# A change to a kernel

A Trainium2 kernel in Tile for eight cores. Each change is traced through the code before it is run; then its result is given, and at the end why.

## The inputs

From the reference program:

~~~python
D_MODEL = 1024
BATCH = 1
SEQ = 512
DEPTH = 1
CHUNK = 64
N_MEM = 256
EPS = 1e-6
NEG_INF = -1e30
N_NORMS = 6
BRANCH_DIM = D_MODEL // 2
N_BRANCH = 3
HEAD_DIM = 64
A_Q_HEADS = BRANCH_DIM // HEAD_DIM
A_KV_HEADS = 2
A_GROUP = A_Q_HEADS // A_KV_HEADS
A_Q_DIM = A_Q_HEADS * HEAD_DIM
A_KV_DIM = A_KV_HEADS * HEAD_DIM
WINDOW = 128
WINDOW_CHUNKS = WINDOW // CHUNK
ATT_BLOCK = 128
SGU_CHUNK = 128
SGU_GROUPS = 4
SGU_DIM = BRANCH_DIM
SGU_GROUP_DIM = SGU_DIM // SGU_GROUPS
POOL_WINDOWS = (2, 4, 8, 16)
POOL_GROUPS = 4
POOL_DIM = BRANCH_DIM
POOL_GROUP_DIM = POOL_DIM // POOL_GROUPS
IN_SIZES = (A_Q_DIM, A_KV_DIM, A_KV_DIM, SGU_DIM, SGU_DIM, POOL_DIM, N_BRANCH * D_MODEL)
IN_DIM = A_Q_DIM + 2 * A_KV_DIM + 2 * SGU_DIM + POOL_DIM + N_BRANCH * D_MODEL
MEM_HEADS = 4
MEM_HEAD_DIM = 128
MEM_DIM = MEM_HEADS * MEM_HEAD_DIM
D_FF = 4 * D_MODEL
kernel_name = "hybrid_gated_parallel_streaming_trunk"
_drawn_inputs = setup_float32
def setup_float32(seed: int = 0) -> dict:
    key = jax.random.key(0)
    ks = jax.random.split(key, 20)
    f32 = jnp.float32
    def dense(k, shape, fan_in):
        return jax.random.normal(k, shape, f32) * (fan_in ** -0.5)
    return {
        "x": jax.random.normal(ks[0], (BATCH, SEQ, D_MODEL), f32),
        "mem": jax.random.normal(ks[1], (BATCH, N_MEM, D_MODEL), f32),
        "g_norm": 1.0 + 0.1 * jax.random.normal(ks[2], (DEPTH, N_NORMS, D_MODEL), f32),
        "g_mem": 1.0 + 0.1 * jax.random.normal(ks[3], (DEPTH, D_MODEL), f32),
        "w_in": dense(ks[4], (DEPTH, D_MODEL, IN_DIM), D_MODEL),
        "attn_sinks": 0.5 * jax.random.normal(ks[5], (DEPTH, A_Q_HEADS), f32),
        "w_spatial": dense(ks[6], (DEPTH, SGU_GROUPS, SGU_CHUNK, SGU_CHUNK), SGU_CHUNK),
        "b_spatial": 1.0 + 0.1 * jax.random.normal(ks[7], (DEPTH, SGU_GROUPS, SGU_CHUNK), f32),
        "g_sgu": 1.0 + 0.1 * jax.random.normal(ks[8], (DEPTH, SGU_DIM), f32),
        "w_pool": dense(ks[9], (DEPTH, POOL_GROUPS, POOL_GROUP_DIM, POOL_GROUP_DIM), POOL_GROUP_DIM),
        "pool_scale": 1.0 + 0.1 * jax.random.normal(ks[10], (DEPTH, POOL_DIM), f32),
        "w_branch": dense(ks[11], (DEPTH, N_BRANCH, BRANCH_DIM, D_MODEL), BRANCH_DIM),
        "w_out": dense(ks[12], (DEPTH, D_MODEL, D_MODEL), D_MODEL),
        "w_q_mem": dense(ks[13], (DEPTH, D_MODEL, MEM_DIM), D_MODEL),
        "w_kv_mem": dense(ks[14], (DEPTH, D_MODEL, 2 * MEM_DIM), D_MODEL),
        "w_o_mem": dense(ks[15], (DEPTH, MEM_DIM, D_MODEL), MEM_DIM),
        "w_up": dense(ks[16], (DEPTH, D_MODEL, D_FF), D_MODEL),
        "w_down": dense(ks[17], (DEPTH, D_FF, D_MODEL), D_FF),
    }
def setup_float32(seed=0):
    import zlib
    import numpy as np
    out = dict(_drawn_inputs(seed))
    spreads = {}
    factors = {'attn_sinks': 23.983}
    for name, (base, spread) in spreads.items():
        noise = np.random.default_rng([zlib.crc32(name.encode()), seed]).standard_normal(out[name].shape)
        drawn = base * np.exp(spread * noise) if base else spread * noise
        out[name] = __import__('jax').numpy.asarray(drawn.astype(out[name].dtype))
    for name, factor in factors.items():
        out[name] = (out[name] * factor).astype(out[name].dtype)
    return out
def setup_inputs():
    return {k: jnp.asarray(v).astype(jnp.bfloat16) for k, v in setup_float32(0).items()}
~~~

## The kernel

This version passes the check below.

~~~python
import concourse.bass as bass
from concourse import mybir
A8 = ("core_a", "core_b", "hbm")
A4 = ("core_a", "core_b")
BF = mybir.dt.bfloat16
F32R = mybir.dt.float32r
F32 = mybir.dt.float32
ACT = mybir.ActivationFunctionType
OP = mybir.AluOpType
AX = mybir.AxisListType
ENG = mybir.EngineType
G = [list(range(8))]
EPS = 1e-6
NEG = -1e30
def input_shard_spec():
    return {
        "attn_sinks": (None, A8),
        "w_spatial": (None, A4, None, None),
        "b_spatial": (None, A4, None),
        "g_sgu": (None, A8),
        "w_branch": (None, None, None, A8),
        "w_out": (None, A8, None),
        "w_kv_mem": (None, None, A8),
        "w_up": (None, None, A8),
        "w_down": (None, A8, None),
    }
def kernel(tc, ins, outs):
    nc = tc.nc
    with tc.sbuf_pool(name="sb", bufs=1) as sb, tc.sbuf_pool(name="wk", bufs=2) as wk, \
            tc.psum_pool(name="ps", bufs=5) as ps, tc.psum_pool(name="pt", bufs=2) as pt, \
            tc.psum_pool(name="pw", bufs=1) as pwp:
        xch = dict(
            sstA=sb.tile([128, 8, 4], F32, name="sstA", tag="sstA"),
            ycA=sb.tile([128, 8, 256], BF, name="ycA", tag="ycA"),
            ybA=sb.tile([128, 8, 256], BF, name="ybA", tag="ybA"),
            yaA=sb.tile([128, 8, 256], BF, name="yaA", tag="yaA"),
            kvA=sb.tile([128, 8, 256], BF, name="kvA", tag="kvA"),
            hfA0=sb.tile([128, 8, 128], BF, name="hfA0", tag="hfA0"),
            hfA2=sb.tile([128, 8, 128], BF, name="hfA2", tag="hfA2"),
            hfA1=sb.tile([128, 8, 256], BF, name="hfA1", tag="hfA1"),
            eA0=sb.tile([128, 8, 256], BF, name="eA0", tag="eA0"),
            eA1=sb.tile([128, 8, 256], BF, name="eA1", tag="eA1"),
            dA0=sb.tile([128, 8, 256], BF, name="dA0", tag="dA0"),
            dA1=sb.tile([128, 8, 128], BF, name="dA1", tag="dA1"),
            dA2=sb.tile([128, 8, 128], BF, name="dA2", tag="dA2"),
            oA=sb.tile([128, 8, 512], BF, name="oA", tag="oA"),
        )
        names = list(xch)
        with tc.collective(replica_groups=G, shared_outs=[t[:] for t in xch.values()], sems=len(names)) as cc:
            def exch(nm, src, **kw):
                dst, sem = xch[nm][:], cc.sems[names.index(nm)]
                inc = cc.remote_dma_broadcast_einops(dst, src, remote_sem=sem, **kw)
                cc.wait_inc(sem, inc, acquire=[dst])
            with tc.manual_schedule(engines={ENG.PE, ENG.Activation, ENG.DVE, ENG.Pool, ENG.SP}):
                body(tc, nc, ins, ins["x"][0], outs[0], sb, wk, ps, pt, pwp, xch, exch)
AG = "R p f -> S p R f"
def body(tc, nc, ins, x, out, sb, wk, ps, pt, pwp, xch, exch):
    te, ve, se, ge, sp = nc.tensor, nc.vector, nc.scalar, nc.gpsimd, nc.sync
    def T(shape, dt, name, tag=None):
        return sb.tile(shape, dt, name=name, tag=tag or name)
    def W(shape, dt, name, tag, bufs=None):
        return wk.tile(shape, dt, name=name, tag=tag, **({"bufs": bufs} if bufs else {}))
    def P(name, dt=F32, cols=512):
        return ps.tile([128, cols], dt, name=name, tag="mm")
    def PT(name, dt=BF, cols=1024):
        return pt.tile([128, cols], dt, name=name, tag="tr")
    def after(dma, inst):
        tc.add_manual_dep(dma.ins, inst.ins.name,
                          mybir.DependencyInfo(mybir.DependencyClass.Sync, mybir.DependencyReason.DATA), reason="pace")
        return dma
    xt = T([128, 4, 1024], BF, "xt", "b1")
    gv_in = T([128, 128], BF, "gv_in")
    se.dma_start(out=gv_in[0:48, :], in_=ins["g_norm"][0].rearrange("j (k p) -> (j k) p", p=128))
    for i in range(4):
        sp.dma_start(out=xt[:, i, :], in_=x[i * 128:(i + 1) * 128, :])
    psc_in = T([4, 128], BF, "psc_in")
    se.dma_start(out=psc_in[:], in_=ins["pool_scale"][0].rearrange("(g p) -> g p", p=128))
    gmem = T([128, 8], BF, "gmem")
    pid = sp.partition_id()
    kvh = pid // 4
    win_v = ins["w_in"][0].rearrange("(k p) c -> p k c", p=128)
    wsv = T([128, 8, 64], BF, "wsv")
    wqk = T([128, 8, 128], BF, "wqk")
    wvc = T([128, 8, 128], BF, "wvc")
    wsu = T([128, 8, 64], BF, "wsu")
    wg = T([128, 8, 384], BF, "wg", "b3")
    def load_in(dst, col, n=64):
        return sp.dma_start(out=dst, in_=win_v[:, :, bass.ds(col, n)])
    load_in(wsv[:], pid * 64 + 1280)
    load_in(wqk[:, :, 0:64], pid * 64)
    load_in(wqk[:, :, 64:128], kvh * 64 + 512)
    load_in(wsu[:], pid * 64 + 768)
    load_in(wvc[:, :, 0:64], kvh * 64 + 640)
    load_in(wvc[:, :, 64:128], pid * 64 + 1792)
    for n in (0, 2):
        load_in(wg[:, :, n * 128:(n + 1) * 128], pid * 128 + (2304 + 1024 * n), 128)
    wpl = T([128, 4, 128], BF, "wpl")
    sp.dma_start(out=wpl[:], in_=ins["w_pool"][0].rearrange("g c d -> c g d"))
    wb = ins["w_branch"][0]
    wb2 = T([128, 4, 128], BF, "wb2")
    sp.dma_start(out=wb2[:], in_=wb[2].rearrange("(g c) d -> c g d", c=128))
    se.preload_act_table_set("exp_and_others")
    ident_f = T([128, 128], F32, "ident_f")
    ge.memset(ident_f[:], 0.0)
    ge.affine_select(out=ident_f[:], in_=ident_f[:], compare_op=OP.not_equal, fill=1.0, base=0,
                     pattern=[[-1, 128]], channel_multiplier=1)
    dts = T([128, 128], F32, "dts")
    ge.iota(dts[:], pattern=[[1, 128]], base=0, channel_multiplier=-1, allow_small_or_imprecise_dtypes=True)
    tp1 = T([128, 128], F32, "tp1")
    ge.iota(tp1[:], pattern=[[1, 128]], base=1, channel_multiplier=0, allow_small_or_imprecise_dtypes=True)
    sink = T([128, 1], BF, "sink")
    ge.dma_start(out=sink[:], in_=ins["attn_sinks"][0].partition_broadcast(128))
    mask = T([128, 2, 256], BF, "mask")
    ge.memset(mask[:], 0.0)
    ge.memset(mask[0:64, :, 192:256], NEG)
    ge.memset(mask[64:128, 1, 0:64], NEG)
    ge.memset(mask[:, 0, 0:128], NEG)
    gsgu = T([128, 64], BF, "gsgu")
    ge.dma_start(out=gsgu[:], in_=ins["g_sgu"][0].partition_broadcast(128))
    wsp = T([128, 128], BF, "wsp")
    ge.dma_start(out=wsp[:], in_=ins["w_spatial"][0, 0])
    bsp = T([1, 128], BF, "bsp")
    ge.dma_start(out=bsp[:], in_=ins["b_spatial"][0])
    ge.dma_start(out=gmem[:], in_=ins["g_mem"][0].rearrange("(p k) -> p k", k=8))
    wz = T([128, 512], BF, "wz")
    ve.memset(wz[:], 0.5)
    pwm = [pwp.tile([128, 512], F32, name="pwm", tag="pwm")]
    def warm(n, cols=512):
        for _ in range(n):
            te.matmul(pwm[0][:, 0:cols], wz[:, 0:128], wz[:, 0:cols], start=True, stop=True)
    warm(5)
    ones_f = T([128, 128], F32, "ones_f")
    ve.memset(ones_f[:], 1.0)
    nhalf = T([128, 4], F32, "nhalf")
    ve.memset(nhalf[:], -0.5)
    epst = T([128, 1], F32, "epst")
    ve.memset(epst[:], EPS)
    ones = T([1, 64], BF, "ones")
    ve.memset(ones[:], 1.0)
    wtab = T([128, 4, 2], F32, "wtab")
    for gi in range(4):
        ve.memset(wtab[:, gi, 0:1], float(2 << gi))
        ve.memset(wtab[:, gi, 1:2], 1.0 / (2 << gi))
    wsel = T([128, 2], F32, "wsel")
    ident = T([128, 128], BF, "ident")
    ve.tensor_copy(ident[:], ident_f[:])
    gcol = T([128, 52], F32, "gcol")
    rtp = T([128, 128], F32, "rtp")
    ve.reciprocal(rtp[:], tp1[:])
    ones_r = T([128, 128], F32R, "ones_r")
    ve.tensor_copy(ones_r[:], ones_f[:])
    pairm = T([128, 128], F32, "pairm")
    ve.tensor_copy(pairm[:, 0:64], ident_f[:, 64:128])
    ve.tensor_add(pairm[:, 0:64], pairm[:, 0:64], ident_f[:, 0:64])
    ve.tensor_copy(pairm[:, 64:128], pairm[:, 0:64])
    def gc(j):
        return gcol[:, j * 8:j * 8 + 8]
    hT = T([128, 8, 512], BF, "hT", "b2")
    msx = T([128, 4], F32, "msx")
    rs = T([128, 4], F32, "rs")
    dg = T([128, 4, 128], F32R, "dg")
    rsB = T([128, 512], F32, "rsB")
    def sq(i):
        junk = W([128, 1024], BF, f"jx{i}", "junk")
        se.activation(junk[:], xt[:, i, :], ACT.Square, scale=1.0 / 32, accum_out=msx[:, i:i + 1])
    def xT(i):
        tp = PT(f"tpx{i}")
        for k in range(8):
            te.transpose(tp[:, k * 128:(k + 1) * 128], xt[:, i, k * 128:(k + 1) * 128], ident[:])
        return tp
    def xT3():
        tp, tpb = PT("tpx3"), P("tpx3b", BF, 1024)
        for k in (5, 6, 7, 0, 1, 2, 3, 4):
            te.transpose((tp if k < 5 else tpb)[:, k * 128:(k + 1) * 128], xt[:, 3, k * 128:(k + 1) * 128], ident[:])
        return tp, tpb
    def xev(i, tp, lo, hi):
        ve.tensor_tensor(out=hT[:, lo:hi, i * 128:(i + 1) * 128],
                         in0=tp[:, lo * 128:hi * 128].rearrange("p (k t) -> p k t", k=hi - lo),
                         in1=gc(0)[:, lo:hi].unsqueeze(2).broadcast_to([128, hi - lo, 128]), op=OP.mult)
    def row_factor(i):
        s2 = slice(i, i + 2)
        ge.tensor_scalar(out=msx[:, s2], in0=msx[:, s2], scalar1=EPS, scalar2=None, op0=OP.add)
        ge.tensor_tensor(out=rs[:, s2], in0=msx[:, s2], in1=nhalf[:, s2], op=OP.pow)
    def diag(eng, i):
        eng.tensor_scalar(out=dg[:, i, :], in0=ident_f[:], scalar1=rs[:, i:i + 1], scalar2=None, op0=OP.mult)
    def rsrow(i):
        te.matmul(prs[i // 2][:, 0:256], ones_r[:], dg[:, i:i + 2, :].rearrange("p i t -> p (i t)"), start=True, stop=True)
    def sv(i):
        for k in range(8):
            te.matmul(psv[:, i * 64:i * 64 + 64], hT[:, k, i * 128:(i + 1) * 128], wsv[:, k, :], start=k == 0, stop=k == 7)
    for i in range(4):
        if i == 0:
            tpg = PT("tpg")
            te.transpose(tpg[:, 0:48], gv_in[0:48, :], ident[0:48, 0:48])
            ve.tensor_copy(gcol[:, 0:48], tpg[:, 0:48])
        tp = xT(i) if i < 3 else xT3()
        sq(i)
        if i < 3:
            xev(i, tp, 0, 8)
        else:
            xev(i, tp[0], 0, 5)
            for k in range(5, 8):
                se.activation(hT[:, k, 384:512], tp[1][:, k * 128:(k + 1) * 128], ACT.Copy, scale=gcol[:, k:k + 1])
        if i == 1:
            row_factor(0)
            diag(ge, 0)
            diag(ge, 1)
    row_factor(2)
    bandE = T([128, 128], BF, "bandE")
    bandD = T([128, 128], BF, "bandD")
    bandF = T([128, 128], BF, "bandF")
    tri = T([128, 128], F32, "tri")
    wm = T([128, 1], F32, "wm")
    tmpc = T([128, 128], F32, "tmpc")
    ge.tensor_copy(wsel[:], wtab[:, bass.ds(ge.partition_id() // 2, 1), :])
    ge.tensor_scalar(out=tri[:], in0=dts[:], scalar1=0.0, scalar2=None, op0=OP.is_ge)
    tmpd = T([128, 128], F32, "tmpd")
    ge.tensor_scalar(out=tmpd[:], in0=dts[:], scalar1=wsel[:, 0:1], scalar2=None, op0=OP.is_lt)
    ge.tensor_mul(tri[:], tri[:], tmpd[:])
    ge.tensor_scalar(out=wm[:], in0=wsel[:, 0:1], scalar1=-128.0, scalar2=None, op0=OP.add)
    ge.tensor_scalar(out=tmpd[:], in0=tri[:], scalar1=wsel[:, 1:2], scalar2=None, op0=OP.mult)
    ge.tensor_sub(bandD[:], tmpd[:], ident_f[:])
    ge.tensor_scalar(out=bandE[:], in0=dts[:], scalar1=wm[:], scalar2=wsel[:, 1:2], op0=OP.is_lt, op1=OP.mult)
    ge.tensor_scalar(out=tmpc[:], in0=rtp[:], scalar1=wsel[:, 1:2], scalar2=None, op0=OP.max)
    ge.tensor_mul(tmpc[:], tmpc[:], tri[:])
    ge.tensor_sub(bandF[:], tmpc[:], ident_f[:])
    psv = P("psv")
    prs = [P(f"prs{h}") for h in range(2)]
    pqk = [P(f"pqk{h}") for h in range(2)]
    def qk(h):
        for k in range(8):
            te.matmul(pqk[h][:, 0:256], wqk[:, k, :], hT[:, k, h * 256:h * 256 + 256], start=k == 0, stop=k == 7)
    sv(0)
    sv(1)
    qk(0)
    rsrow(0)
    qk(1)
    diag(ve, 2)
    diag(ve, 3)
    rsrow(2)
    qT = T([64, 512], BF, "qT")
    kT = T([64, 512], BF, "kT")
    svf = T([128, 4, 64], F32, "svf")
    sv2 = T([128, 256], F32, "sv2")
    svv = svf[:].rearrange("p t c -> p (t c)")
    GC, GA = 0.7978845608028654, 0.044715 ** 0.5
    gv = T([128, 4, 64], F32, "gv")
    gvv = gv[:].rearrange("p t c -> p (t c)")
    gsq = T([128, 4, 64], F32, "gsq")
    sst = T([128, 4], F32, "sst")
    rs8 = T([128, 4], F32, "rs8")
    se.copy(qT[:, 0:256], pqk[0][0:64, 0:256])
    se.copy(rsB[:, 0:256], prs[0][:, 0:256])
    ve.tensor_scalar(out=rs8[:], in0=rs[:], scalar1=0.125, scalar2=None, op0=OP.mult)
    ve.tensor_mul(kT[:, 0:256], pqk[0][64:128, 0:256], rsB[64:128, 0:256])
    se.copy(qT[:, 256:512], pqk[1][0:64, 0:256])
    se.copy(rsB[:, 256:512], prs[1][:, 0:256])
    ve.tensor_mul(kT[:, 256:512], pqk[1][64:128, 0:256], rsB[64:128, 256:512])
    pss = [P(f"pss{i}") for i in range(2)]
    def scores(n):
        o = pss[n // 2][:, (n % 2) * 256:(n % 2) * 256 + 256]
        te.matmul(o, ident[:], mask[:, 0 if n == 0 else 1, :], start=True, stop=False)
        q = qT[:, n * 128:(n + 1) * 128]
        if n == 0:
            te.matmul(o[:, 128:256], q, kT[:, 0:128], start=False, stop=True)
        else:
            te.matmul(o, q, kT[:, (n - 1) * 128:(n + 1) * 128], start=False, stop=True)
    scores(0)
    scores(1)
    sv(2)
    sv(3)
    scores(2)
    scores(3)
    def sgu_gelu():
        ve.scalar_tensor_tensor(out=sv2[:], in0=sv2[:], scalar=1.0, in1=svv, op0=OP.add, op1=OP.mult)
        se.activation(sv2[:], sv2[:], ACT.Tanh, scale=GC)
    pvc = P("pvc")
    for tt in range(4):
        for k in range(8):
            te.matmul(pvc[:, tt * 128:(tt + 1) * 128], hT[:, k, tt * 128:(tt + 1) * 128], wvc[:, k, :], start=k == 0, stop=k == 7)
    nsink = T([128, 1], F32, "nsink")
    ve.tensor_scalar(out=nsink[:], in0=sink[:], scalar1=-1.0, scalar2=None, op0=OP.mult)
    sinkf = T([128, 1], F32, "sinkf")
    ve.tensor_copy(sinkf[:], sink[:])
    mx = T([128, 4], F32, "mx")
    negm = T([128, 4], F32, "negm")
    pa = T([128, 4, 256], BF, "pa")
    sm = T([128, 4], F32, "sm")
    es = T([128, 4], F32, "es")
    rden = T([128, 4], F32, "rden")
    def softmax_max(i):
        s2 = slice(2 * i, 2 * i + 2)
        ve.tensor_reduce(out=mx[:, s2], in_=pss[i][:].rearrange("p (n k) -> p n k", n=2), axis=AX.X, op=OP.max)
        ve.tensor_mul(mx[:, s2], mx[:, s2], rs8[:, s2])
        ve.tensor_scalar(out=negm[:, s2], in0=mx[:, s2], scalar1=-1.0, scalar2=nsink[:], op0=OP.mult, op1=OP.min)
    def softmax_exp(i):
        s2 = slice(2 * i, 2 * i + 2)
        for n in (2 * i, 2 * i + 1):
            se.activation(pa[:, n, :], pss[i][:, (n % 2) * 256:(n % 2) * 256 + 256], ACT.Exp,
                          scale=rs8[:, n:n + 1], bias=negm[:, n:n + 1], accum_out=sm[:, n:n + 1])
        se.activation(es[:, s2], negm[:, s2], ACT.Exp, bias=sinkf[:])
    gsh = T([128, 64], BF, "gsh")
    gvg = T([128, 4, 64], F32, "gvg")
    vc = T([128, 4, 128], BF, "vc")
    suf = T([128, 256], F32, "suf")
    su2 = T([128, 256], F32, "su2")
    uT2 = T([128, 256], F32, "uT2")
    paT = T([128, 4, 2, 128], BF, "paT")
    paTf = paT[:].rearrange("p n k q -> p (n k q)")
    tpa = [PT(f"tpa{i}") for i in range(2)]
    pv_ = P("pv")
    ya = T([128, 256], BF, "ya")
    def vc_evac(i):
        ve.tensor_tensor(out=vc[:, i:i + 2, :], in0=pvc[:, i * 128:(i + 2) * 128].rearrange("p (t c) -> p t c", t=2),
                         in1=rs[:, i:i + 2].unsqueeze(2).broadcast_to([128, 2, 128]), op=OP.mult)
    def softmax_scale(i):
        s2 = slice(2 * i, 2 * i + 2)
        ve.tensor_add(sm[:, s2], sm[:, s2], es[:, s2])
        ve.reciprocal(rden[:, s2], sm[:, s2])
        for n in (2 * i, 2 * i + 1):
            ve.tensor_scalar(out=pa[:, n, :], in0=pa[:, n, :], scalar1=rden[:, n:n + 1], scalar2=None, op0=OP.mult)
    def paT_mm(i):
        for n in (2 * i, 2 * i + 1):
            for kh in range(2):
                if n == 0 and kh == 0:
                    continue
                j = (n % 2) * 2 + kh
                te.transpose(tpa[i][:, j * 128:(j + 1) * 128], pa[:, n, kh * 128:(kh + 1) * 128], ident[:])
    def paT_evac(i):
        lo = 128 if i == 0 else 0
        return ve.tensor_copy(paTf[:, i * 512 + lo:i * 512 + 512], tpa[i][:, lo:512])
    def pvm(i):
        for n in (2 * i, 2 * i + 1):
            o = pv_[64 * i:64 * i + 64, (n % 2) * 128:(n % 2) * 128 + 128]
            if n:
                te.matmul(o, vc[:, n - 1, 0:64], paT[:, n, 0, :], start=True, stop=False)
            te.matmul(o, vc[:, n, 0:64], paT[:, n, 1, :], start=n == 0, stop=True)
    gth = T([128, 3, 512], F32, "gth")
    gate = T([128, 3, 512], BF, "gate")
    pgs = {}
    def gate_mm(n, lo=0, hi=8):
        if n not in pgs:
            pgs[n] = P(f"pg{n}")
        for k in range(lo, hi):
            te.matmul(pgs[n][:], wg[:, k, n * 128:(n + 1) * 128], hT[:, k, :], start=k == 0, stop=k == 7)
    def gate_act(n):
        ve.tensor_mul(gth[:, n, :], pgs[n][:], rsB[:])
        se.activation(gate[:, n, :], gth[:, n, :], ACT.Tanh, scale=0.5)
    wspT = T([128, 128], BF, "wspT")
    rsg = T([128, 4], F32, "rsg")
    rsg2 = T([128, 4], F32, "rsg2")
    vn = T([128, 4, 64], BF, "vn")
    def warm_gate(lo, hi):
        if 0 not in pgs:
            pgs[0] = pwp.tile([128, 512], F32, name="pg0", tag="pwm")
        gate_mm(0, lo, hi)
    def pool_mm():
        for n in range(4):
            o = pp[64 * (n // 2):64 * (n // 2) + 64, (n % 2) * 128:(n % 2) * 128 + 128]
            te.matmul(o, vc[:, n, 64:128], (bandF if n == 0 else bandD)[:], start=True, stop=n == 0)
            if n:
                te.matmul(o, vc[:, n - 1, 64:128], bandE[:], start=False, stop=True)
    wbd = T([128, 2, 8, 128], BF, "wbd")
    load_in(wg[:, :, 128:256], pid * 128 + (2304 + 1024), 128)
    sp.dma_start(out=wbd[0:64], in_=wb[0:2].rearrange("b (r c) d -> c b r d", c=64))
    mt_ = T([128, 2, 1024], BF, "mt")
    sp.dma_start(out=mt_[:], in_=ins["mem"][0].rearrange("(i p) c -> p i c", p=128))
    wkv = T([128, 8, 128], BF, "wkv")
    sp.dma_start(out=wkv[:], in_=ins["w_kv_mem"][0].rearrange("(p k) c -> p k c", k=8))
    softmax_max(0)
    softmax_exp(0)
    ve.tensor_tensor(out=svf[:], in0=psv[:, 0:256].rearrange("p (t c) -> p t c", t=4),
                     in1=rs[:].unsqueeze(2).broadcast_to([128, 4, 64]), op=OP.mult)
    se.activation(sv2[:], svv, ACT.Square, scale=GA)
    softmax_max(1)
    softmax_exp(1)
    sgu_gelu()
    softmax_scale(0)
    warm_gate(0, 2)
    paT_mm(0)
    vc_evac(0)
    ve.scalar_tensor_tensor(out=gvv, in0=sv2[:], scalar=1.0, in1=svv, op0=OP.add, op1=OP.mult)
    se.activation(gsq[:], gv[:], ACT.Square)
    ge.tensor_scalar(out=gsh[:], in0=gsgu[:], scalar1=0.5, scalar2=None, op0=OP.mult)
    ge.tensor_mul(gvg[:], gv[:], gsh[:].unsqueeze(1).broadcast_to([128, 4, 64]))
    paT_evac(0)
    for tt in (2, 3):
        se.activation(vc[:, tt, :], pvc[:, tt * 128:(tt + 1) * 128], ACT.Copy, scale=rs[:, tt:tt + 1])
    softmax_scale(1)
    sst_ev = ve.tensor_reduce(out=sst[:], in_=gsq[:], axis=AX.X, op=OP.add)
    exch("sstA", sst[:], repeat=AG)
    sstA = xch["sstA"]
    ge.tensor_copy(wbd[64:128], wbd[0:64])
    psu = P("psu")
    for k in range(8):
        for th in range(2):
            te.matmul(psu[64 * th:64 * th + 64, 0:256], wsu[:, k, :], hT[:, k, th * 256:th * 256 + 256],
                      start=k == 0, stop=k == 7)
    warm_gate(2, 4)
    pvm(0)
    paT_mm(1)
    tps = PT("tps")
    te.transpose(tps[:, 0:128], wsp[:], ident[:])
    te.transpose(tps[:, 128:132], psc_in[:], ident[0:4, 0:4])
    for th in range(2):
        hp = slice(64 * th, 64 * th + 64)
        if th == 1:
            paT_evac(1)
        ve.tensor_mul(suf[hp, :], psu[hp, 0:256], rsB[hp, th * 256:th * 256 + 256])
    se.activation(su2[:], suf[:], ACT.Square, scale=GA)
    pp = P("pp")
    pool_mm()
    warm_gate(4, 6)
    pvm(1)
    yc = T([128, 256], BF, "yc")
    se.copy(yc[:], pp[:, 0:256])
    ya_ev = se.copy(ya[:], pv_[:, 0:256])
    exch("yaA", ya[:], repeat=AG)
    yaA = xch["yaA"]
    exch("ycA", yc[:], repeat=AG)
    ycA = xch["ycA"]
    ve.tensor_copy(wspT[:], tps[:, 0:128])
    ve.tensor_copy(gcol[:, 48:52], tps[:, 128:132])
    ve.memset(wspT[64:128, 0:64], 0.0)
    ve.scalar_tensor_tensor(out=su2[:], in0=su2[:], scalar=1.0, in1=suf[:], op0=OP.add, op1=OP.mult)
    se.activation(su2[:], su2[:], ACT.Tanh, scale=GC)
    ve.tensor_reduce(out=rsg[:], in_=sstA[:].rearrange("p r f -> p f r"), axis=AX.X, op=OP.add)
    ve.tensor_scalar(out=rsg[:], in0=rsg[:], scalar1=0.25 / 512, scalar2=EPS, op0=OP.mult, op1=OP.add)
    ge.tensor_tensor(out=rsg2[:], in0=rsg[:], in1=nhalf[:], op=OP.pow)
    ge.tensor_mul(wb2[:], wb2[:], gcol[:, 48:52].unsqueeze(2).broadcast_to([128, 4, 128]))
    warm_gate(6, 8)
    gate_act(0)
    pwm[0] = pwp.tile([128, 512], F32, name="pwm2", tag="pwm")
    wos = T([128, 1024], BF, "wos")
    after(sp.dma_start(out=wos[:], in_=ins["w_out"][0]), ya_ev)
    xr = T([128, 512], BF, "xr")
    for h in range(2):
        sp.dma_start(out=xr[64 * h:64 * h + 64, :], in_=x[bass.ds(pid * 64, 64), h * 512:(h + 1) * 512])
    gb = [T([128, 512], BF, f"gb{j}") for j in range(3)]
    def load_gb(j):
        for h in range(2):
            sp.dma_start(out=gb[j][64 * h:64 * h + 64, :],
                         in_=ins["g_norm"][0, 2 * j + 1, h * 512:(h + 1) * 512].partition_broadcast(64))
    load_gb(0)
    tpw = PT("tpw")
    for g in range(4):
        te.transpose(tpw[:, g * 128:(g + 1) * 128], wpl[:, g, :], ident[:])
    gate_mm(2)
    wplT = T([128, 4, 2, 2, 64], BF, "wplT")
    for cp in range(2):
        se.copy(wplT[:, :, :, cp, :], tpw[:, 0:512].rearrange("p (g r c) -> p g r c", g=4, r=2))
    ve.tensor_mul(vn[:], gvg[:], rsg2[:].unsqueeze(2).broadcast_to([128, 4, 64]))
    ve.scalar_tensor_tensor(out=uT2[:], in0=su2[:], scalar=1.0, in1=suf[:], op0=OP.add, op1=OP.mult)
    gate_act(2)
    psp = P("psp")
    for th in range(2):
        o = psp[64 * th:64 * th + 64, 0:256]
        te.matmul(o.rearrange("p (n j) -> p n j", n=2), ones[:], bsp[:].unsqueeze(1).broadcast_to([1, 2, 128]), start=True, stop=False)
        for n in range(2):
            te.matmul(o[:, n * 128:n * 128 + 128], vn[:, 2 * th + n, :], wspT[:], start=False, stop=n == 1)
    yb = T([128, 256], BF, "yb")
    yb_ev = ve.scalar_tensor_tensor(out=yb[:], in0=psp[:, 0:256], scalar=0.5, in1=uT2[:], op0=OP.mult, op1=OP.mult)
    exch("ybA", yb[:], repeat=AG)
    ybA = xch["ybA"]
    wq = T([128, 8, 512], BF, "wq", "b1")
    wq_ld = sp.dma_start(out=wq[:], in_=ins["w_q_mem"][0].rearrange("(k p) c -> p k c", p=128))
    wom = T([128, 4, 1024], BF, "wom")
    after(wq_ld, yb_ev)
    sp.dma_start(out=wom[:], in_=ins["w_o_mem"][0].rearrange("(k p) c -> p k c", p=128))
    load_gb(1)
    mg = [T([128, 512], BF, f"mg{i}") for i in range(3)]
    mgb = T([128, 4, 8, 16], BF, "mgb")
    def branch(b, yA, w, last=False):
        pb = [P(f"pb{b}{th}") for th in range(2)]
        for R in range(8):
            for th in range(2):
                hp = slice(64 * th, 64 * th + 64)
                te.matmul(pb[th][:, 0:256], w[hp, R, :], yA[hp, R, :], start=R == 0, stop=R == 7)
        for th in range(2):
            sl = slice(th * 256, th * 256 + 256)
            ve.scalar_tensor_tensor(out=mg[b][:, sl], in0=gate[:, b, sl], scalar=1.0, in1=pb[th][:, 0:256],
                                    op0=OP.add, op1=OP.mult)
            if last:
                ve.tensor_tensor(out=mgb[:, :, 4 * th:4 * th + 4].rearrange("p q s j -> p s q j"),
                                 in0=mg[b][:, sl].rearrange("p (s q j) -> p s q j", s=4, q=4),
                                 in1=mg[2][:, sl].rearrange("p (s q j) -> p s q j", s=4, q=4), op=OP.add)
    branch(0, yaA, wbd[:, 0])
    wpb = T([128, 8, 128], BF, "wpb")
    for hf in range(2):
        pw = P(f"pw{hf}")
        for q in range(4):
            R = hf * 4 + q
            te.matmul(pw[:, q * 128:(q + 1) * 128], wplT[:, R // 2, R % 2, :, :].rearrange("p a c -> p (a c)"),
                      wb2[:, R // 2, :], start=True, stop=True)
        se.copy(wpb[:, hf * 4:hf * 4 + 4, :].rearrange("p r d -> p (r d)"), pw[:])
    gate_mm(1)
    gate_act(1)
    branch(2, ycA, wpb)
    ve.tensor_add(mg[2][:], mg[0][:], mg[2][:])
    se.preload_act_table_set("natural_log_exp_and_others")
    branch(1, ybA, wbd[:, 1], last=True)
    def partial_out(nm, terms, dst, scale, widths):
        dn = T([128, 8 * 512], BF, f"dn{nm}", "b3")
        c0 = 0
        for c, wd in enumerate(widths):
            d = dn[:, 8 * c0:8 * (c0 + wd)].rearrange("p (h q f) -> p h q f", h=2, q=4)
            for q0 in (0, 2):
                pds = [P(f"pd{nm}{c}{q}") for q in (q0, q0 + 1)]
                for m, (l, w) in enumerate(terms):
                    for q, pd in zip((q0, q0 + 1), pds):
                        for h in range(2):
                            te.matmul(pd[:, h * wd:h * wd + wd], l(q), w[:, h * 512 + c0:h * 512 + c0 + wd],
                                      start=m == 0 and h == 0, stop=m == len(terms) - 1 and h == 1)
                src = [pd[:, 0:2 * wd].rearrange("p (h f) -> p h f", h=2) for pd in pds]
                ve.tensor_scalar(out=d[:, :, q0, :], in0=src[0], scalar1=scale, scalar2=None, op0=OP.mult)
                se.activation(d[:, :, q0 + 1, :], src[1], ACT.Copy, scale=scale)
            exch(f"{dst}{c}", d.rearrange("p h q f -> p (h q) f"), rearrange="R (S j) q f -> S (q j) R f")
            c0 += wd
    def sum_parts(nm, dst, widths):
        pz = P(nm)
        c0 = 0
        for c, wd in enumerate(widths):
            for R in range(8):
                te.matmul(pz[:, c0:c0 + wd], ident[:], xch[f"{dst}{c}"][:, R, :], start=R == 0, stop=R == 7)
            c0 += wd
        return pz
    partial_out("y", [(lambda q: mgb[:, q].rearrange("p s j -> p (s j)"), wos)], "eA", 0.5, (256, 256))
    def exp_ln(r, src, bias):
        se.activation(r, src, ACT.Ln, scale=1.0 / 1024, bias=bias)
        se.activation(r, r, ACT.Exp, scale=-0.5)
    def sums(nm, cols, n):
        pr = P(f"pr{nm}")
        te.matmul(pr[:, 0:n], pairm[:], cols, start=True, stop=True)
        return pr
    def square_sum(nm, src, acc):
        junk = W([128, 512], BF, f"j{nm}", "junk5")
        se.activation(junk[:], src, ACT.Square, accum_out=acc)
    xs_ = T([128, 1], F32, "xs_")
    xx = T([128, 1], F32, "xx")
    square_sum("xr", xr[:], xs_[:])
    pxx = sums("xx", xs_[:], 1)
    ve.tensor_copy(xx[:], pxx[:, 0:1])
    msm = T([128, 2], F32, "msm")
    rsm = T([128, 2], F32, "rsm")
    mT = T([128, 8, 256], BF, "mT")
    dgm = T([128, 2, 128], F32R, "dgm")
    for i in range(2):
        tp = PT(f"tpm{i}")
        mv = mt_[:, i, :].rearrange("t (p k) -> t k p", k=8)
        for k in range(8):
            te.transpose(tp[:, k * 128:(k + 1) * 128], mv[:, k, :], ident[:])
        ve.tensor_tensor(out=mT[:, :, i * 128:(i + 1) * 128], in0=tp[:].rearrange("p (k t) -> p k t", k=8),
                         in1=gmem[:].unsqueeze(2).broadcast_to([128, 8, 128]), op=OP.mult)
        junk = W([128, 1024], BF, f"jm{i}", "junk")
        se.activation(junk[:], mt_[:, i, :], ACT.Square, scale=1.0 / 32, accum_out=msm[:, i:i + 1])
    ge.tensor_scalar(out=msm[:], in0=msm[:], scalar1=EPS, scalar2=None, op0=OP.add)
    ge.tensor_tensor(out=rsm[:], in0=msm[:], in1=nhalf[:, 0:2], op=OP.pow)
    y1 = sum_parts("y1", "eA", (256, 256))
    def rowproj(nm, lhs, w, nk):
        o = P(nm)
        for k in range(nk):
            for h in range(2):
                te.matmul(o[64 * h:64 * h + 64, :], lhs[:, k, :], w[:, k, h * 512:(h + 1) * 512],
                          start=k == 0, stop=k == nk - 1)
        return o
    def residual_norm(nm, y, g, xin, xx, xo, gj, dst, each=None, fill=0, mid=None, mid2=None):
        s = T([128, 3], F32, f"s{nm}")
        r = T([128, 2], F32, f"r{nm}")
        w = T([128, 4], F32, f"w{nm}")
        u = W([128, 512], F32, f"u{nm}", "rt")
        ju = W([128, 512], F32, f"ju{nm}", "ju")
        square_sum(f"{nm}0", y, s[:, 0:1])
        ve.tensor_scalar(out=w[:, 0:1], in0=xx, scalar1=1.0 / 1024, scalar2=EPS, op0=OP.mult, op1=OP.add)
        ve.tensor_scalar(out=w[:, 1:2], in0=xx, scalar1=-1.0, scalar2=None, op0=OP.mult)
        ve.tensor_mul(u[:], y, g[:])
        warm(2)
        p0 = sums(f"{nm}0", s[:, 0:1], 1)
        if mid:
            mid()
        else:
            warm(3)
        square_sum(f"{nm}1", u[:], s[:, 1:2])
        ve.scalar_tensor_tensor(out=ju[:], in0=u[:], scalar=2.0, in1=xin[:], op0=OP.mult, op1=OP.mult, accum_out=s[:, 2:3])
        exp_ln(r[:, 0:1], p0[:, 0:1], epst[:])
        if mid2:
            se.copy(rsmB[:], pkv[:, 256:512])
        p1 = sums(f"{nm}1", s[:, 1:3], 2)
        warm(fill)
        tot = T([128, 2], F32, f"tot{nm}")
        ve.tensor_copy(tot[:], p1[:, 0:2])
        ve.scalar_tensor_tensor(out=w[:, 2:3], in0=tot[:, 0:1], scalar=r[:, 0:1], in1=tot[:, 1:2], op0=OP.mult, op1=OP.add)
        ve.scalar_tensor_tensor(out=w[:, 2:3], in0=w[:, 2:3], scalar=r[:, 0:1], in1=w[:, 1:2], op0=OP.mult, op1=OP.max)
        exp_ln(r[:, 1:2], w[:, 2:3], w[:, 0:1])
        if mid2:
            mid2()
        ve.scalar_tensor_tensor(out=xo[:], in0=u[:], scalar=r[:, 0:1], in1=xin[:], op0=OP.mult, op1=OP.add)
        hb = W([128, 512], BF, f"hb{nm}", "hb")
        ve.tensor_scalar(out=hb[:], in0=xo[:], scalar1=r[:, 1:2], scalar2=None, op0=OP.mult)
        tp = PT(f"tp{nm}")
        for j in range(4):
            te.transpose(tp[:, j * 128:(j + 1) * 128], hb[:, j * 128:(j + 1) * 128], ident[:])
        for h in range(2):
            ve.tensor_tensor(out=dst[:, 4 * h:4 * h + 4, :],
                             in0=tp[:, 0:512].rearrange("p (j h t) -> p h j t", j=4, h=2)[:, h],
                             in1=gc(gj)[:, 4 * h:4 * h + 4].unsqueeze(2).broadcast_to([128, 4, 64]), op=OP.mult)
            if each:
                each(h)
        ve.tensor_sub(w[:, 3:4], w[:, 2:3], w[:, 1:2])
        return w[:, 3:4]
    x1 = T([128, 512], F32, "x1")
    hmT = T([128, 8, 64], BF, "hmT")
    pkv = P("pkv")
    rsmB = T([128, 256], F32, "rsmB")
    kv = T([128, 256], BF, "kv")
    def kv_mm():
        for k in range(8):
            te.matmul(pkv[:, 0:256], wkv[:, k, :], mT[:, k, :], start=k == 0, stop=k == 7)
        for i in range(2):
            ge.tensor_scalar(out=dgm[:, i, :], in0=ident_f[:], scalar1=rsm[:, i:i + 1], scalar2=None, op0=OP.mult)
        te.matmul(pkv[:, 256:512], ones_r[:], dgm[:].rearrange("p i t -> p (i t)"), start=True, stop=True)
    def kv_out():
        nonlocal_ev.append(ve.tensor_mul(kv[:], pkv[:, 0:256], rsmB[:]))
    nonlocal_ev = []
    xx1 = residual_norm("a", y1[:], gb[0], xr, xx[:], x1, 2, hmT, fill=5, mid=kv_mm, mid2=kv_out)
    exch("kvA", kv[:], repeat=AG)
    kvA = xch["kvA"]
    wup = T([128, 8, 512], BF, "wup")
    wup_ld = sp.dma_start(out=wup[:], in_=ins["w_up"][0].rearrange("(k p) c -> p k c", p=128))
    after(wup_ld, nonlocal_ev[0])
    wdn = T([128, 4, 1024], BF, "wdn", "b2")
    sp.dma_start(out=wdn[:], in_=ins["w_down"][0].rearrange("(k p) c -> p k c", p=128))
    load_gb(2)
    pq = P("pq")
    for h in range(4):
        for k in range(8):
            te.matmul(pq[:, h * 64:(h + 1) * 64], wq[:, k, h * 128:(h + 1) * 128], hmT[:, k, :], start=k == 0, stop=k == 7)
    qm = T([128, 4, 64], BF, "qm")
    ve.tensor_copy(qm[:].rearrange("p h t -> p (h t)"), pq[:, 0:256])
    tpv = PT("tpv")
    for h in range(4):
        for m in range(2):
            j = h * 2 + m
            te.transpose(tpv[:, j * 128:(j + 1) * 128], kvA[:, 4 + h, m * 128:(m + 1) * 128], ident[:])
    vm = T([128, 4, 2, 128], BF, "vm")
    se.copy(vm[:].rearrange("p h m d -> p (h m d)"), tpv[:])
    pms = P("pms")
    for h in range(4):
        a, b = h // 2, h % 2
        te.matmul(pms[64 * a:64 * a + 64, b * 256:(b + 1) * 256], qm[:, h, :], kvA[:, h, :], start=True, stop=True)
    warm(5)
    mm = T([128, 2], F32, "mm_")
    sc = 128.0 ** -0.5
    ve.tensor_reduce(out=mm[:], in_=pms[:].rearrange("p (b m) -> p b m", b=2), axis=AX.X, op=OP.max)
    ve.tensor_scalar(out=mm[:], in0=mm[:], scalar1=-sc, scalar2=None, op0=OP.mult)
    pm = T([128, 2, 256], BF, "pm")
    sms = T([128, 2], F32, "sms")
    rds = T([128, 2], F32, "rds")
    for b in range(2):
        se.activation(pm[:, b, :], pms[:, b * 256:(b + 1) * 256], ACT.Exp, scale=sc, bias=mm[:, b:b + 1], accum_out=sms[:, b:b + 1])
    ve.reciprocal(rds[:], sms[:])
    for b in range(2):
        ve.tensor_scalar(out=pm[:, b, :], in0=pm[:, b, :], scalar1=rds[:, b:b + 1], scalar2=None, op0=OP.mult)
    tpm = PT("tpm")
    for b in range(2):
        for m in range(2):
            j = b * 2 + m
            te.transpose(tpm[:, j * 128:(j + 1) * 128], pm[:, b, m * 128:(m + 1) * 128], ident[:])
    pmT = T([128, 2, 2, 2, 64], BF, "pmT")
    ve.tensor_copy(pmT[:].rearrange("p b m a t -> p (b m a t)"), tpm[:, 0:512])
    po = P("po")
    for h in range(4):
        a, b = h // 2, h % 2
        for m in range(2):
            te.matmul(po[:, h * 64:(h + 1) * 64], vm[:, h, m, :], pmT[:, b, m, a, :], start=m == 0, stop=m == 1)
    oT = T([128, 4, 64], BF, "oT")
    ve.tensor_copy(oT[:].rearrange("p h t -> p (h t)"), po[:, 0:256])
    warm(1)
    ym = rowproj("ym", oT, wom, 4)
    x2 = T([128, 512], F32, "x2")
    hfm = T([128, 8, 64], BF, "hfm")
    HF = {0: (0, 2), 2: (2, 4), 1: (4, 8)}
    def hf_send(h):
        for p in ((0, 2), (1,))[h]:
            lo, hi = HF[p]
            exch(f"hfA{p}", hfm[:, lo:hi, :].rearrange("p k t -> p (k t)"), repeat=AG)
    residual_norm("c", ym[:], gb[1], x1, xx1, x2, 4, hfm,
                  hf_send, fill=5)
    warm(6)
    ht = T([128, 4, 4, 8, 16], BF, "ht")
    pu = [P(f"pu{m}") for m in range(4)]
    def up(m, p):
        lo, hi = HF[p]
        hfA = xch[f"hfA{p}"][:].rearrange("p r (k t) -> p r k t", k=hi - lo)
        for k in range(lo, hi):
            te.matmul(pu[m][:].rearrange("p (r t) -> p r t", r=8), wup[:, k, m * 128:(m + 1) * 128], hfA[:, :, k - lo, :],
                      start=k == 0, stop=k == 7)
    for p in (0, 2):
        for m in range(4):
            up(m, p)
    for m in range(4):
        up(m, 1)
        rl = W([128, 512], BF, f"rl{m}", "rl")
        se.activation(rl[:], pu[m][:], ACT.Relu)
        ve.tensor_mul(ht[:, m].rearrange("p q s j -> p s q j"), rl[:].rearrange("p (s q j) -> p s q j", s=8, q=4),
                      rl[:].rearrange("p (s q j) -> p s q j", s=8, q=4))
    partial_out("f", [(lambda q, m=m: ht[:, m, q].rearrange("p s j -> p (s j)"), wdn[:, m]) for m in range(4)], "dA", 1.0, (256, 128, 128))
    pz = sum_parts("pz", "dA", (256, 128, 128))
    xo = T([128, 512], BF, "xo")
    se_ = T([128, 1], F32, "se_")
    re = T([128, 1], F32, "re")
    ue = W([128, 512], F32, "ue", "rt")
    square_sum("e", pz[:], se_[:])
    ve.tensor_mul(ue[:], pz[:], gb[2][:])
    pe_ = sums("e", se_[:], 1)
    exp_ln(re[:], pe_[:, 0:1], epst[:])
    ve.scalar_tensor_tensor(out=xo[:], in0=ue[:], scalar=re[:], in1=x2[:], op0=OP.mult, op1=OP.add)
    exch("oA", xo[:], repeat=AG)
    oA = xch["oA"]
    ov = out[0].rearrange("(r t) (h f) -> h t r f", r=8, h=2)
    for h in range(2):
        (sp, se)[h].dma_start(out=ov[h], in_=oA[64 * h:64 * h + 64, :, :])
~~~

## The check

Each version is built for the chip and then run in the instruction-level simulator with its race detector on. The run must end, and the outputs must be finite and agree with the reference within bounds. A version can fail by a data race, a semaphore race, a deadlock, NaN or inf, wrong values, a read of memory that it has not written, or a refusal by the build. The simulator fills memory that was never written with NaN and refuses most reads of bytes that still belong to an earlier tile. Tile gives a tile its slot at its first write; tiles of one tag take their slots in the order in which the code first writes them, while other ready work may be reordered; a deadlock over slots is found when the kernel is built.

## Change 1, to the kernel above

~~~diff
--- before.py
+++ after.py
@@ -1,5 +1,11 @@
 import concourse.bass as bass
 from concourse import mybir
+from concourse.replica_groups import (
+    TRN2_NUM_CORES_PER_NODE as NODE,
+    PhysicalAddress,
+    get_dma_mask_from_physical,
+    logical_to_physical_core_id,
+)
 A8 = ("core_a", "core_b", "hbm")
 A4 = ("core_a", "core_b")
 BF = mybir.dt.bfloat16
@@ -51,10 +57,22 @@
                 dst, sem = xch[nm][:], cc.sems[names.index(nm)]
                 inc = cc.remote_dma_broadcast_einops(dst, src, remote_sem=sem, **kw)
                 cc.wait_inc(sem, inc, acquire=[dst])
+            def to_rank0(nm, src):
+                sem = cc.sems[names.index(nm)]
+                for arm in tc.SwitchCoreId([ENG.Pool]):
+                    rank = arm.logical % 8
+                    phys = [logical_to_physical_core_id(arm.logical % NODE - rank + r, arm.node_id_4, trn_type="TRN2")
+                            for r in range(8)]
+                    masks = [get_dma_mask_from_physical(p, phys[0]) for p in phys]
+                    to = PhysicalAddress.from_phys(phys[0])
+                    cc.remote_dma(xch[nm][:, rank, :], src, remote_sem=sem, pid=to.pnc, routing_id=to.rid,
+                                  dma_engine_mask=masks[rank])
+                    if rank == 0:
+                        cc.wait_inc(sem, sum(bin(m).count("1") for m in masks), acquire=[xch[nm][:]])
             with tc.manual_schedule(engines={ENG.PE, ENG.Activation, ENG.DVE, ENG.Pool, ENG.SP}):
-                body(tc, nc, ins, ins["x"][0], outs[0], sb, wk, ps, pt, pwp, xch, exch)
+                body(tc, nc, ins, ins["x"][0], outs[0], sb, wk, ps, pt, pwp, xch, exch, to_rank0)
 AG = "R p f -> S p R f"
-def body(tc, nc, ins, x, out, sb, wk, ps, pt, pwp, xch, exch):
+def body(tc, nc, ins, x, out, sb, wk, ps, pt, pwp, xch, exch, to_rank0):
     te, ve, se, ge, sp = nc.tensor, nc.vector, nc.scalar, nc.gpsimd, nc.sync
     def T(shape, dt, name, tag=None):
         return sb.tile(shape, dt, name=name, tag=tag or name)
@@ -714,7 +732,7 @@
     pe_ = sums("e", se_[:], 1)
     exp_ln(re[:], pe_[:, 0:1], epst[:])
     ve.scalar_tensor_tensor(out=xo[:], in0=ue[:], scalar=re[:], in1=x2[:], op0=OP.mult, op1=OP.add)
-    exch("oA", xo[:], repeat=AG)
+    to_rank0("oA", xo[:])
     oA = xch["oA"]
     ov = out[0].rearrange("(r t) (h f) -> h t r f", r=8, h=2)
     for h in range(2):
~~~

### Trace

1. The diff, hunk by hunk.
 - Hunk 1 imports `NODE`, `PhysicalAddress`, `get_dma_mask_from_physical` and `logical_to_physical_core_id`.
 - Hunk 2 adds `to_rank0(nm, src)`. It touches `cc.sems[names.index(nm)]`, the slice `xch[nm][:, rank, :]`, and a switch over core ids on Pool. It has one wait, under `if rank == 0`.
 - Hunk 2 also passes `to_rank0` to `body`, and hunk 3 adds the parameter to the signature.
 - Hunk 4 replaces `exch("oA", xo[:], repeat=AG)` by `to_rank0("oA", xo[:])`. The readers of `oA`, two output DMAs, are not altered.

2. Imports and plumbing. The call passes fourteen earlier arguments and then `to_rank0`, and the signature lists them in the same order. `tc`, `cc`, `xch`, `names` and `ENG` are all bound where the closure uses them. The imported functions' bodies are not printed, so their signatures cannot be confirmed here.

3. Shapes of the new transfer. `xo` is `[128, 512]` bf16 and `oA` is `[128, 8, 512]`, so `xch["oA"][:, rank, :]` is `[128, 512]`. Source and destination agree, at 1024 bytes per partition and 128 KiB per transfer. Both are SBUF and the dtypes match, so no cast is involved. For rank 0 the columns are row 0, for rank 3 row 3, and for rank 7 row 7. The eight slices are disjoint, so no two senders write the same bytes.

4. Semaphore index. `names` ends in `"oA"`, index 13 of 14, and `sems=len(names)` gives 14 semaphores. No other exchange uses index 13: each name is exchanged once, and the old `oA` broadcast is gone. Could another increment meet the rank 0 wait? By the printed indices, none does.

5. Count on rank 0. The wait is `sum(bin(m).count("1") for m in masks)`, where each mask is that of sender p towards `phys[0]`. A sender of rank r passes `masks[r]`, built from the same `phys` list. So the wait expects exactly one unit per engine bit of each of the eight senders. Whether `remote_dma` adds one per bit is in builder code that is not printed. The Trainium skill's page on DMA says that each participating engine's last descriptor is a strongly ordered +1 write, and that only the full count means all data landed. Waiting for the whole sum is consistent with that.

6. The loop over arms. Rank 0 runs `rank = 0`: it sends `xo` to itself at row 0, then waits for all eight senders. Rank 3 runs `rank = 3`: it sends to `phys[0]`, row 3, and skips the wait. Rank 7 does the same with row 7. Does rank 0 hang? All eight ranks reach the call without depending on rank 0's later work, since every earlier exchange has completed its data path into `xo`. No cycle is visible.

7. Source readiness. `xo` is written by the `ve.scalar_tensor_tensor` just before, and the send reads `xo[:]`. The dependency is carried by the tile's access history, and nothing rewrites `xo` afterwards. The source is not overwritten while a transfer is in flight.

8. Destinations: where do bytes of `oA` arrive? In every arm, `to = PhysicalAddress.from_phys(phys[0])`. The address expression `xch[nm][:, rank, :]` is written in local terms, but `pid=to.pnc, routing_id=to.rid` place the write in the SBUF of rank 0. So rank 0's `oA` receives rows 0 to 7. On rank 1, none of the eight senders addresses that core. The same holds for ranks 2 to 7.

9. Who reads `oA`? The closing loop is unchanged: `(sp, se)[h].dma_start(out=ov[h], in_=oA[64 * h:64 * h + 64, :, :])` for h = 0 and 1. It stands outside any core switch, so all eight cores run it. On rank 0 it reads partitions 0–63 and then 64–127, all of them landed after the wait with `acquire=[xch[nm][:]]`. On rank 1 it reads the same 64 × 8 × 512 elements twice, from that core's own `oA`.

10. Is there another writer of `oA` on ranks 1 to 7? The tile is created as `oA=sb.tile([128, 8, 512], BF, name="oA", tag="oA")` in a pool with `bufs=1`. Its tag is its own, so no other tile lends it earlier contents. Searching the body for `oA` gives only the call, the alias `oA = xch["oA"]` and the two output DMAs. There is no memset and no local copy of `xo` into the core's own row. Before the change, `exch` with `"R p f -> S p R f"` wrote all eight rows on every receiving core S. That was the only write, and it has been removed for seven of eight cores.

11. Does a dependency order the reads on those cores in a way that helps? A wait could at most delay the DMA; it cannot supply data. Within the program trace the tile looks written, so the build need not object. At run time the bytes on ranks 1 to 7 still hold the simulator's fill for memory that was never written, which is NaN, and the DMA's source is 8 KiB per partition of it.

12. Could only rank 0's output count? `out` is `outs[0]`, written in full by each core, and the printed code does not show which core's copy is compared. That would spare the comparison, but not the reads of unwritten SBUF on seven cores, which the check names as a failure in its own right. The doubt remains as the main route to a pass.

13. Remaining places. `se` and `sp` issue the output DMAs, both allowed for SBUF to DRAM. No pool grows, no PSUM bank is touched, and no crossbar transpose is in the kernel, so the hang from transposes beside remote writes does not arise.

14. Weighing. The count and the addressing on rank 0 appear consistent, with some doubt over unprinted builder calls. The fault certain on every schedule is that ranks 1 to 7 read an `oA` that no core has written. The forecast is a read of never-written memory in the two last DMAs; if the simulator reported only its consequence, it would be NaN in the output.

Verdict before the run: it reads memory that it has not written, or goes out of bounds (chance of passing: 30 in 100).

### Result

The version read memory that it had not written, or went out of bounds.

~~~text
concourse.bass_interp.WorkerFailure: Worker process crashed during simulation: 2 (exit code 1), 3 (exit code 1), 5 (exit code 1), 6 (exit code 1), 7 (exit code 1), 8 (exit code 1)
Worker 2 raised RuntimeError: Attempt to read data for sbuf tensor oA_122 (id: 19) accessed memory that's uninitialized
(The other workers' errors are in this exception's `raised`, and on stderr.)
~~~

## Trying a fix

Steps 8 to 11 found this: worker 2's uninitialized `oA_122` is the `oA` of a core that `to_rank0` never addresses, read by the unguarded output DMAs. Errors of workers 3, 5, 6, 7 and 8 are not printed, likely the same. The reads belong in the `rank == 0` arm.

~~~diff
--- before.py
+++ after.py
@@ -70,4 +70,7 @@
                     if rank == 0:
                         cc.wait_inc(sem, sum(bin(m).count("1") for m in masks), acquire=[xch[nm][:]])
+                        ov = outs[0][0].rearrange("(r t) (h f) -> h t r f", r=8, h=2)
+                        for h in range(2):
+                            nc.gpsimd.dma_start(out=ov[h], in_=xch[nm][64 * h:64 * h + 64, :, :])
             with tc.manual_schedule(engines={ENG.PE, ENG.Activation, ENG.DVE, ENG.Pool, ENG.SP}):
                 body(tc, nc, ins, ins["x"][0], outs[0], sb, wk, ps, pt, pwp, xch, exch, to_rank0)
@@ -734,6 +737,2 @@
     ve.scalar_tensor_tensor(out=xo[:], in0=ue[:], scalar=re[:], in1=x2[:], op0=OP.mult, op1=OP.add)
     to_rank0("oA", xo[:])
-    oA = xch["oA"]
-    ov = out[0].rearrange("(r t) (h f) -> h t r f", r=8, h=2)
-    for h in range(2):
-        (sp, se)[h].dma_start(out=ov[h], in_=oA[64 * h:64 * h + 64, :, :])
~~~

Both reads of `oA` now stand in the rank 0 arm, after the announced count, and are issued from Pool, the engine of that switch. The other seven cores no longer read `oA`. They also write no output, so the main risk is a comparison that takes every core's copy. A smaller risk is the engine-bit total, which the first fault may have hidden. The patch more likely passes than not. Chance of passing: 69 in 100.

The patched version passed the check.

The run confirms that, with both stores in the `rank == 0` arm, no core reads unwritten `oA`, and that the count and the rank 0 output hold; the patched version was not run on a chip. It cures the fault and keeps the gather. It gives up the issue from `sp` and `se`: both stores now come from Pool. That the other listed workers failed alike was a guess, marked likely. `oA` has no other reader to mend.

## Why change 1 failed

The rule that decides the case is the simulator's: a `dma_start` may not read SBUF that nothing has written on its core, and a wait supplies no data. Before the change `exch("oA", xo[:], repeat=AG)` pushed all eight rows to every core, which protected the stores outside any switch.

On a chip the seven ranks would store leftover SBUF bytes to their own `out`. Whether anyone uses those copies is not printed, though the patched version leaves them unwritten.

The trace in hindsight. Steps 8 to 10 decided it. Four details are false, and none bears on the verdict. Step 1 counts four hunks where the diff has three: the signature changes in hunk 2 and the call in hunk 3. Step 2 counts fourteen earlier arguments where the call passes twelve. Step 9 says that rank 1 reads the same elements twice, but its two DMAs read different halves, partitions 0–63 and 64–127. Step 6 has rank 0 wait inside its arm, but `cc.wait_inc` executes nothing there; its finding that no cycle arises stands. Step 5 left open whether `remote_dma` adds one per mask bit, and step 2 the helpers' signatures; the patched version keeps both and passes, so the simulator accepts them. Step 12's doubt is settled: the unwritten read itself fails the run, and the patched version, which stores only on rank 0, passes.

To carry over. When a broadcast is narrowed to one receiving core, check every reader of the destination buffer, on each engine that issues such a read: it must run only on that core, or read only bytes that something else has written on its own core.
